# A change to a kernel

A Trainium2 kernel in raw Bass. Each change is traced through the code before it is run; then its result is given, and at the end why.

## The inputs

From the reference program:

~~~python
D_MODEL = 1024
BATCH = 1
SEQ = 1024
DEPTH = 1
DEC_BATCH = 8
DEC_SEQ = 4
PAST_LEN = 4096
PAGE_SIZE = 128
C_CONV = D_MODEL
CONV_WIDTH = 31
N_HEADS = 8
QK_NOPE = 128
QK_ROPE = 64
V_DIM = 128
Q_LORA = 384
KV_LORA = 256
ROPE_THETA = 10000.0
Q_BLOCK = 128
ATTN_SCALE = (QK_NOPE + QK_ROPE) ** -0.5
D_FF = 2816
FFN_CONV_WIDTH = 3
DN_ALPHA = (2.0 * DEPTH) ** 0.25
DN_BETA = (8.0 * DEPTH) ** -0.25
LN_EPS = 1e-5
RMS_EPS = 1e-6
SPLIT_Q = 2 * C_CONV
SPLIT_KV = SPLIT_Q + Q_LORA
SPLIT_KR = SPLIT_KV + KV_LORA
SPLIT_GATE = SPLIT_KR + QK_ROPE
IN_WIDTH = SPLIT_GATE + 2 * D_MODEL
POOL_NUM, POOL_DEN = 5, 4
kernel_name = 'hybrid_conformer_mla_convffn_deepnorm_step'
~~~

The reference program's inputs, by name, type and shape:

~~~text
x_prompt: float32 [1, 1024, 1024]
x_sample: float32 [8, 4, 1024]
cache_kv_latent: float32 [1, 320, 128, 256]
cache_k_rope: float32 [1, 320, 128, 64]
state_conv: float32 [1, 8, 30, 1024]
state_ffn_conv: float32 [1, 8, 2, 5632]
page_table: int32 [8, 32]
w_in: float32 [1, 1024, 4800]
b_in: float32 [1, 4800]
conv_dw_w: float32 [1, 31, 1024]
conv_dw_b: float32 [1, 1024]
conv_ln_g: float32 [1, 1024]
conv_ln_b: float32 [1, 1024]
w_conv_out: float32 [1, 1024, 1024]
q_norm_g: float32 [1, 384]
w_uq: float32 [1, 384, 1536]
kv_norm_g: float32 [1, 256]
w_uk: float32 [1, 256, 8, 128]
w_uv: float32 [1, 256, 8, 128]
w_mla_out: float32 [1, 1024, 1024]
w_mix_out: float32 [1, 1024, 1024]
ln1_g: float32 [1, 1024]
ln1_b: float32 [1, 1024]
w_up: float32 [1, 1024, 5632]
ffn_dw_w: float32 [1, 3, 5632]
ffn_dw_b: float32 [1, 5632]
w_down: float32 [1, 2816, 1024]
ln2_g: float32 [1, 1024]
ln2_b: float32 [1, 1024]
~~~

## The kernel

This version passes the check below. Parts that the changes do not touch are left out, as marked.

~~~python
from contextlib import ExitStack
import numpy as np
import concourse.bass as bass
from concourse import mybir
F32 = mybir.dt.float32
F32R = mybir.dt.float32r
BF16 = mybir.dt.bfloat16
I32 = mybir.dt.int32
ALU = mybir.AluOpType
ACT = mybir.ActivationFunctionType
AX = mybir.AxisListType
P = 128
D = 1024
S = 1024
NB, NT = 8, 4
# ... lines 16 to 19 left out
H = 8
DN, DR, DV = 128, 64, 128
# ... lines 22 to 25 left out
SCALE = (DN + DR) ** -0.5
# ... lines 27 to 30 left out
C_KR = C_KV + KL
C_G = C_KR + DR
# ... lines 33 to 40 left out
V_GA, V_GB, V_CB, V_LG, V_LB, V_QG, V_KG, V_FB = 22, 30, 38, 46, 54, 62, 65, 67
# ... lines 42 to 44 left out
def program(nc, A, O):
    ctx = ExitStack()
    with ctx:
# ... lines 48 to 110 left out
        pst = ctx.enter_context(nc.psum_tensor("pst", [P, 2, 512], F32))
# ... lines 112 to 137 left out
        orow = [at(f"orow{j}", [P, KL + DR], F32, (Z + 25344, Z + 29888)[j]) for j in range(2)]
# ... lines 139 to 163 left out
        HT = H * NT
# ... lines 165 to 167 left out
        ctb = [at(f"ct{g}", [P, 2, 512], F32, (R0 + 8192 + g * 4096, R0 + 16384 + g * 4096, A0 - 16384 + g * 4096)[g // 2 if g < 4 else 2])
               for g in range(8)]
        kt = [at(f"kt{p}", [P, 2, 2, P], F32, A0 + 16384 + p * 2048) for p in range(4)]
        kb = at("kb", [P, NTL, DR], F32, A0 + 32768)
# ... lines 172 to 174 left out
        selb = at("selb", [P, NB, HT], F32, A0 + 40960)
# ... lines 176 to 178 left out
        qc = [at(f"qc{j}", [P, 4, HT], F32, A0 + 49408 + j * 512) for j in range(2)]
# ... lines 180 to 185 left out
        nmb = at("nmb", [NB, HT], F32, A0 + 50880)
        dfb = at("dfb", [NB, 4, HT], F32, A0 + 51008)
        efb = at("efb", [NB, 4, HT], F32, A0 + 51520)
        tfb = at("tfb", [NB, 4, HT], F32, A0 + 52032)
        lfb = at("lfb", [NB, HT], F32, A0 + 52544)
        rfb = at("rfb", [NB, HT], F32, A0 + 52672)
        ffb = at("ffb", [NB, 4, HT], F32, A0 + 52800)
        qall = at("qall", [P, 3, NB, HT], F32, A0 + 55552)
        pn = at("pn", [NS, HT], F32, Z + 31904)
        sel = at("sel", [P, HT], F32, Z + 32032)
        kr8 = at("kr8", [NS, DR], F32, Z + 31904)
# ... lines 197 to 378 left out
        NG = FT // 2
        PAIRS = (NG - 1) // 2
# ... lines 381 to 424 left out
        part3 = lambda c: slice(c * CH, (c + 1) * CH)
# ... lines 426 to 461 left out
        def _(sp):
# ... lines 463 to 479 left out
            rows = [(0, row(A["b_in"][:, 0:C_KR])), (V_GA, row(A["b_in"][:, C_G:])),
# ... lines 481 to 483 left out
            for r, v in rows:
# ... lines 485 to 497 left out
            with sp.Fori(1, MT) as m:
# ... lines 499 to 527 left out
            with sp.Fori(1, MT // 2) as i:
# ... lines 529 to 535 left out
            HQ = DN + DR
            with sp.Fori(0, H // 2) as i:
# ... lines 538 to 596 left out
            def ffn_load(g, kind):
                n, ns = blk(g, kind)
                sp.wait_ge(lo_done, n + 1)
                if kind in (DOWN0, DOWN1):
                    cols = slice(0, D // 2) if kind == DOWN0 else slice(D // 2, D)
                    rows_ = slice(FT - 2, FT) if g == "last" else bass.ds(g[0] * 4 + 2 * g[1], 2)
                    dst = wraw[:, ns % RAW, :].rearrange("p (k c) -> p k c", k=2)
                    sp.dma_start(dst, w_dn_v[:, rows_, cols]).then_inc(raw_in[ns % RAW], 16)
                else:
                    t = kind in (GATE1, VAL1)
                    c = (P if t else 0) + (F if kind in (VAL0, VAL1) else 0)
                    cols = slice(c, c + P) if g == "first" else bass.ds(g[0] * (4 * P) + (c + 2 * P * (1 + g[1])), P)
# ... lines 609 to 611 left out
            with sp.Fori(0, PAIRS) as i:
# ... lines 613 to 638 left out
        def _(act):
# ... lines 640 to 747 left out
            def spread(c):
                act.wait_ge(cl_p, CP[f"b{c}"] + 1)
                part = slice(c * CH, (c + 1) * CH)
# ... lines 751 to 803 left out
            def latent_rows(ts):
                for t in ts:
# ... lines 806 to 810 left out
                    nc.scalar.activation(orow[j][0:n, :], pst[0:n, j, 0:KL + DR], ACT.Copy).then_inc(orow_r, 1)
# ... lines 812 to 815 left out
            def latent_rows_of_samples():
                for k in range(2):
                    nc.scalar.activation(cnr[:, k * P:(k + 1) * P], pst[0:NS, k, 320:320 + P], ACT.Copy)
                nc.scalar.activation(kr8[:, :], pst[0:NS, 0, 448:448 + DR], ACT.Copy).then_inc(orow_r, 1)
# ... lines 820 to 838 left out
            nc.scalar.activation(kr2[0:DR, :], zbuf[0:DR, 2, :], ACT.Copy).then_inc(rms_h, 1)
            nc.scalar.activation(kr2[DR:P, :], zbuf[0:DR, 2, :], ACT.Copy).then_inc(rms_h, 1)
# ... lines 841 to 858 left out
            nc.scalar.activation(krT[0:DR, :], zbuf[0:DR, 2, S:], ACT.Copy).then_inc(orow_r, 1)
            def cum(i):
                return i if i < 4 else 4 + 2 * (i - 4)
            def act_project(h, s, piece):
                if piece == "rope":
                    act.wait_ge(orow_r, 10)
                    act.wait_ge(qr_t, 3 * h + 3)
                    nc.scalar.activation(qr2[0:DR, :], qrf[0:DR, :], ACT.Copy).then_inc(proj_hi, 1)
# ... lines 867 to 930 left out
            with act.Fori(0, H // 2 - 1) as i:
# ... lines 932 to 936 left out
            def chunk_a(b, j, g):
                act.wait_ge(ct_done, 8 * b + (g + 1))
                nc.scalar.activation(ctb[g][:, 0, :], place(j, TURN[g])[:, 0, :], ACT.Copy).then_inc(ct_a, 1)
                if g // 2 in A_PAIR and g % 2 == 0:
                    nc.scalar.activation(kt[g // 2][:, :, :, :].rearrange("p c w n -> p (c w n)"), psx[0][:, 2, :], ACT.Copy
# ... lines 942 to 957 left out
            def act_sample(b, j, first=False, last=False):
# ... lines 959 to 966 left out
                for g in range(4, 8):
                    chunk_a(b, j, g)
                    if last and g in (4, 7):
                        act.wait_ge(spv_done, 2 * (NB - 1))
                        values_hi(range(g - 4, g) if g == 4 else range(4, MT), slice(0, EARLY))
# ... lines 972 to 979 left out
            with act.Fori(0, NB // 2 - 1) as i:
# ... lines 981 to 988 left out
            values_hi(range(MT - 1), slice(EARLY, S))
            act.wait_ge(cm_p, 3)
            nc.scalar.activation(olr[:, 0, :], psx[1][:, 0, 0:KL], ACT.Copy).then_inc(cm_a, 1)
            values_hi((MT - 1,), slice(EARLY, S))
            act.wait_ge(cm_p, 4)
            nc.scalar.activation(ol[:, 0, :, :].rearrange("p h (b t) -> p b h t", b=NB),
                                 pst[:, 0, 0:NB * HT].rearrange("p (b h t) -> p b h t", h=H, b=NB), ACT.Copy).then_inc(cm_a, 1)
# ... lines 996 to 1090 left out
            def act_ffn(g):
                for kind in kinds(g):
# ... lines 1093 to 1099 left out
                    f = slice(q + v * FT, q + v * FT + 1) if g == "first" else bass.ds(q + v * FT, 1)
# ... lines 1101 to 1119 left out
            with act.Fori(0, PAIRS) as i:
# ... lines 1121 to 1161 left out
        def _(pool):
# ... lines 1163 to 1227 left out
            with pool.Fori(0, H // 2) as i:
# ... lines 1229 to 1301 left out
            with pool.Fori(0, PAIRS) as i:
# ... lines 1303 to 1316 left out
        def _(dve):
# ... lines 1318 to 1330 left out
            with dve.Fori(0, MT // 2) as i:
                for s in range(2):
# ... lines 1333 to 1353 left out
                    rows = gs_ext[s][:, :, :]
                    windows = bass.AP(gs_ext[s], 0, [rows.ap[0], [HALO + NT, NB], [1, NT], [1, CW]])
# ... lines 1356 to 1447 left out
            nc.vector.tensor_tensor(qrt2[0:DR, :], zbuf[DR:P, 2, :], cs[DR:P, :], ALU.mult)
            nc.vector.tensor_tensor(zbuf[0:DR, 2, :], zbuf[0:DR, 2, :], cs[0:DR, :], ALU.mult).then_inc(rms_c, 1)
            dve.wait_ge(rms_c, 3)
            nc.vector.tensor_tensor(zbuf[0:DR, 2, :], zbuf[0:DR, 2, :], qrt2[0:DR, :], ALU.add).then_inc(rms_n, 1)
# ... lines 1452 to 1462 left out
            nc.vector.tensor_tensor(krl[0:DR, :], zbuf[0:DR, 2, :], kr2[0:DR, :].bitcast(F32), ALU.subtract)
            nc.vector.tensor_tensor(krl[DR:P, :], zbuf[0:DR, 2, :], kr2[0:DR, :].bitcast(F32), ALU.subtract
# ... lines 1465 to 1473 left out
            def dve_project(h, s, piece):
                if piece == "rope":
                    dve.wait_ge(proj_done, 2 * h + 1)
                    nc.vector.scalar_tensor_tensor(out=split(qrf[0:DR, :]), in0=psx[0][0:DR, :, 0:CH], scalar=SCALE,
                                                   in1=split(cs[0:DR, :]), op0=ALU.mult, op1=ALU.mult).then_inc(qr_t, 1)
                    nc.vector.scalar_tensor_tensor(out=split(qrt[0:DR, :]), in0=psx[0][DR:P, :, 0:CH], scalar=SCALE,
                                                   in1=split(cs[DR:P, :]), op0=ALU.mult, op1=ALU.mult).then_inc(free[0], 1)
                    dve.wait_ge(free[0], 6 * h + (U2[0] + 2))
                    nc.vector.tensor_tensor(qrf[0:DR, :], qrf[0:DR, :], qrt[0:DR, :], ALU.add).then_inc(qr_t, 1)
                    dve.wait_ge(qr_t, 3 * h + 2)
                    for r in (0, DR):
                        last = nc.vector.tensor_copy(qsr[r:r + DR, bass.ds(h, 1), :].rearrange("p o n -> p (o n)"),
                                                     qrf[0:DR, S:])
                    last.then_inc(qr_t, 1)
                elif piece == "rope_lo":
                    dve.wait_ge(proj_hi, 5 * h + 2 * s + 1)
                    nc.vector.tensor_tensor(qr2[DR:P, :], qrf[0:DR, :], qr2[0:DR, :].bitcast(F32), ALU.subtract
# ... lines 1491 to 1503 left out
            def dve_values(h, r):
                dve.wait_ge(proj_hi, 5 * h + (4 + r))
                rows = slice(2 * r, 2 * r + 2)
                for e in range(2):
                    last = nc.vector.tensor_tensor(vl[e][:, rows, :],
                                                   psx[r % 2][:, 2, :].rearrange("p (k e n) -> p e k n", k=2, e=2)[:, e, :, :],
                                                   vh[:, rows, e, :].bitcast(F32), ALU.subtract)
# ... lines 1511 to 1522 left out
            def dve_prob(h, q):
                for g in range(cum(q + 1) - cum(q)):
                    nb = min(4, q + 1 - 4 * g)
                    dve.wait_ge(pt_hi, 12 * h + (cum(q) + g + 1))
                    cols = slice((q % 2) * P, (q % 2 + 1) * P)
# ... lines 1528 to 1559 left out
            with dve.Fori(0, H // 2 - 1) as i:
# ... lines 1561 to 1568 left out
            for j in range(2):
                nc.vector.memset(qc[j][DR:P, 2, :], 0.0).then_inc(qc_done, 1)
                nc.vector.memset(qc[j][0:DR, 3, :], 0.0).then_inc(qc_done, 1)
            nc.vector.memset(krT[DR:P, :], 0.0).then_inc(qc_done, 1)
            nc.vector.memset(sn[:, :], NEG).then_inc(qc_done, 1)
            nc.vector.reduce_sum(sel[:, :], ident[:, :].rearrange("p (r q) -> p q r", q=HT), axis=AX.X).then_inc(ql_c, 1)
# ... lines 1575 to 1579 left out
            def queries(b, j):
                at_b = lambda x: x.rearrange("p o n -> p (o n)")
                nc.vector.tensor_copy(qc[j][:, 0:2, :], qall[:, 0:2, bass.ds(b, 1), :].rearrange("p k o n -> p k (o n)")
                                      ).then_inc(qc_done, 1)
                nc.vector.tensor_copy(qc[j][0:DR, 2, :], at_b(qall[0:DR, 2, bass.ds(b, 1), :])).then_inc(qc_done, 1)
                nc.vector.tensor_copy(qc[j][DR:P, 3, :], at_b(qall[DR:P, 2, bass.ds(b, 1), :])).then_inc(qc_done, 1)
            def chunk_v(b, j, g):
                dve.wait_ge(ct_done, 8 * b + (g + 1))
                nc.vector.tensor_copy(ctb[g][:, 1, :], place(j, TURN[g])[:, 1, :]).then_inc(ct_v, 1)
                if g // 2 in V_PAIR and g % 2 == 0:
                    nc.vector.tensor_copy(kt[g // 2][:, :, :, :].rearrange("p c w n -> p (c w n)"), psx[0][:, 2, :]
                                          ).then_inc(ct_v, 1)
            def new_scores(b, first):
# ... lines 1593 to 1595 left out
                nc.vector.tensor_tensor(sn[0:HT, :], W[0:HT, 256:256 + NS],
# ... lines 1597 to 1604 left out
            def prob_v(b, turned):
                dve.wait_ge(spt_done, b + 2)
                nc.vector.tensor_copy(px[:, 4:8, :].rearrange("p t q -> p (t q)"), turned[:, 1, :])
                nc.vector.tensor_copy(pn[:, :], W[0:NS, 288:288 + HT]).then_inc(spt_v, 1)
# ... lines 1609 to 1633 left out
            with dve.Fori(0, NB // 2 - 1) as i:
# ... lines 1635 to 1643 left out
            nc.vector.tensor_reduce(out=nmb[:, :], in_=maxes.rearrange("b (j q) -> b q j", q=HT), axis=AX.X, op=ALU.min
                                    ).then_inc(cm_v, 1)
            dve.wait_ge(cm_v, 2)
            over_groups = lambda x: x[:, :].unsqueeze(1).to_broadcast([NB, 4, HT])
            nc.vector.tensor_tensor(dfb[:, :, :], over_groups(nmb), maxes.rearrange("b (j q) -> b j q", q=HT), ALU.subtract
                                    ).then_inc(cm_v, 1)
            dve.wait_ge(cm_a, 1)
            nc.vector.tensor_tensor(tfb[:, :, :], efb[:, :, :], sums.rearrange("b (j q) -> b j q", q=HT), ALU.mult
# ... lines 1652 to 1662 left out
            over_q = lambda x: x.unsqueeze(2).to_broadcast([P, NB, HT])
            nc.vector.tensor_tensor(selb[:, :, :], sel[:, :].unsqueeze(1).to_broadcast([P, NB, HT]), over_q(fac[:, :]),
                                    ALU.mult).then_inc(cm_v, 1)
            def values_lo(ks, cols=slice(0, S)):
# ... lines 1667 to 1674 left out
            nc.vector.tensor_copy(ol[:, 1, :, :].rearrange("p h (b t) -> p b h t", b=NB),
                                  pst[:, 1, 0:NB * HT].rearrange("p (b h t) -> p b h t", h=H, b=NB)).then_inc(cm_v, 1)
# ... lines 1677 to 1847 left out
            with dve.Fori(0, PAIRS) as i:
# ... lines 1849 to 1876 left out
            def y_gain(t):
# ... lines 1878 to 1881 left out
                for h in range(2):
                    cols = slice(h * 512, (h + 1) * 512)
# ... lines 1884 to 1930 left out
        def _(pe):
# ... lines 1932 to 2030 left out
            with pe.Fori(CSUM, MT) as m:
# ... lines 2032 to 2083 left out
            def latent_rows(ts):
                for t in ts:
                    cols, j = slice(t * P, (t + 1) * P), t % 2
# ... lines 2087 to 2090 left out
                    last = nc.tensor.transpose(pst[:, j, KL:KL + DR], zbuf[0:DR, 2, cols], ident[0:DR, 0:DR])
                    if t >= 6:
                        last = nc.tensor.transpose(pst[0:NS, j, 320:320 + P], zbuf[:, j, S:], ident[:, :])
                    if t == 6:
                        last = nc.tensor.transpose(pst[0:NS, j, 448:448 + DR], zbuf[0:DR, 2, S:], ident[0:DR, 0:DR])
# ... lines 2096 to 2108 left out
            def project(q, wh, wl, k0, c):
                cols = slice(c * CH, (c + 1) * CH)
# ... lines 2111 to 2127 left out
            def pe_key(h, s):
                wh, wl = slot3(whi, N2 + 2 * s), slot3(wlo, N2 + 2 * s)
                pe.wait_ge(free[0], 6 * h + (U2[0] + 2))
                for c in range(2):
                    cols = slice(c * 512, (c + 1) * 512)
# ... lines 2133 to 2135 left out
            def pe_values(h, i2, r):
# ... lines 2137 to 2144 left out
                for t in (2 * r, 2 * r + 1):
                    cols = slice(t * P, (t + 1) * P)
# ... lines 2147 to 2149 left out
            def pe_scores(h, i):
# ... lines 2151 to 2155 left out
                cols = slice(i * P, (i + 1) * P)
                for c, (k0, k1) in enumerate(key_parts(i)):
                    ks, n = slice(k0, k1), k1 - k0
# ... lines 2159 to 2228 left out
            pe.sem_inc(pv_done, 1)
            pe_rope(0, 0)
            pe_query(0, 0)
            pe_key(0, 0)
            pe.wait_ge(orow_r, 9)
            for r in range(2):
                pe_values(0, 0, r)
            for h in range(2):
                pe_head(h, h, True, 0, first=True)
            with pe.Fori(1, H // 2 - 1) as i:
                for s in range(2):
                    pe_head(2 * i + s, s, True, i)
            pe_head(H - 2, 0, True, H // 2 - 1)
            pe_head(H - 1, 1, False, H // 2 - 1)
            pe.wait_ge(pt_lo, 12 * H + 2)
            pe.wait_ge(ql_r, 4)
            pe.wait_ge(free[0], U2[0] + 6 * H + 1)
            pe.wait_ge(free[1], U2[1] + 5 * H + 1)
            pe.wait_ge(o_read, 4 * H + 2)
            for half in range(2):
                for x in range(4):
                    h = 4 * half + x
                    last = nc.tensor.matmul(psx[0][x * NS:(x + 1) * NS, half, 0:KL], qsn[:, h, :],
                                            wukT[:, h, :, :].rearrange("p k n -> p (k n)"), start=True, stop=True)
            last.then_inc(ql_p, 1)
            pe.wait_ge(ql_r, 5)
            pe.wait_ge(ql_c, 3)
            for half in range(2):
                for k in range(2):
                    last = nc.tensor.transpose(pst[:, k, half * P:(half + 1) * P], qlr[:, half, k * P:(k + 1) * P], ident[:, :])
            last.then_inc(ql_p, 1)
            pe.wait_ge(ql_c, 4)
            pe.wait_ge(ql_r, 6)
            def head(b, j, first):
                if not first:
                    pe.wait_ge(or_done, b)
                dst = W[0:HT, 256:256 + NS]
                for k in range(2):
                    nc.tensor.matmul(dst, qc[j][:, k, :], cnT[:, k, :], start=k == 0, stop=False)
                nc.tensor.matmul(dst, qc[j][:, 2, :], krT[:, :], start=False, stop=True).then_inc(nw_done, 1)
            def turn(b, j, g, first, half):
                if g % 2 == 0:
                    pe.wait_ge(c_in_q[j][g // 2], 16 * half + 16)
                    pe.wait_ge(k_in[g // 2], 16 * b + 16)
                if g == 5:
                    if not first:
                        pe.wait_ge(spt_a, b)
                        pe.wait_ge(spt_v, b)
                elif g >= 2:
                    before = {2: 0, 3: 1, 4: 3, 6: 4, 7: 5}[g]
                    pe.wait_ge(ct_a, A_ALL * b + A_CHUNK[before])
                    pe.wait_ge(ct_v, V_ALL * b + V_CHUNK[before])
                elif not first:
                    pe.wait_ge(ct_a, A_ALL * b + (A_CHUNK[6 + g] - A_ALL))
                    pe.wait_ge(ct_v, V_ALL * b + (V_CHUNK[6 + g] - V_ALL))
                dst = place(j, TURN[g])
                for v in range(4):
                    for k in range(2):
                        last = nc.tensor.transpose(dst[:, k, v * P:(v + 1) * P], cb[j][:, 4 * g + v, k * P:(k + 1) * P],
                                                   ident[:, :])
                if g % 2 == 0:
                    pair = g // 2
                    if pair == 2:
                        pe.wait_ge(ct_v, V_ALL * b + V_PAIR[1])
                    elif pair:
                        pe.wait_ge(ct_a, A_ALL * b + A_PAIR[pair - 1])
                    elif not first:
                        pe.wait_ge(ct_a, A_ALL * b + (A_PAIR[3] - A_ALL))
                    for v in range(4):
                        t = 8 * pair + 2 * v
                        last = nc.tensor.transpose(psx[0][:, 2, v * P:(v + 1) * P],
                                                   kb[:, t:t + 2, :].rearrange("p t c -> p (t c)"), ident[:, :])
                last.then_inc(ct_done, 1)
            def scores(b, j, r, first=False):
                if r == 0:
                    pe.wait_ge(ct_a, A_ALL * b + A_CHUNK[3])
                    pe.wait_ge(ct_v, V_ALL * b + V_CHUNK[3])
                    pe.wait_ge(qc_done, 3 * b + 9)
                    if not first:
                        pe.wait_ge(ex_done, b)
                else:
                    pe.wait_ge(ct_a, A_ALL * b + A_ALL)
                    pe.wait_ge(ct_v, V_ALL * b + V_ALL)
                for step in range(4):
                    for x in range(4):
                        g = 4 * r + x
                        out = pst[x * HT:(x + 1) * HT, r, :]
                        if step < 2:
                            nc.tensor.matmul(out, qc[j][:, step, :], ctb[g][:, step, :], start=step == 0, stop=False)
                        else:
                            out = out.rearrange("q (w e n) -> q e w n", w=2, e=2)[:, step - 2, :, :]
                            last = nc.tensor.matmul(out, qc[j][:, step, :], kt[g // 2][:, g % 2, :, :], start=False,
                                                    stop=step == 3)
                last.then_inc(sc_done, 1)
            def prob_turn(b, turned):
                pe.wait_ge(ex_done, b + 1)
                for t in range(8):
                    nc.tensor.transpose(turned[:, t // 4, (t % 4) * P:(t % 4 + 1) * P], ex[:, t * P:(t + 1) * P],
                                        ident[:, :])
                nc.tensor.transpose(W[0:NS, 288:288 + P], ex[:, 1024:], ident[:, :]).then_inc(spt_done, 1)
            def values(b, j):
                pe.wait_ge(spt_a, b + 1)
                pe.wait_ge(spt_v, b + 1)
                for t in range(8):
                    for x in range(4):
                        last = nc.tensor.matmul(W[x * HT:(x + 1) * HT, 0:KL], px[:, t, x * HT:(x + 1) * HT],
                                                cb[j][:, 16 * (t // 4) + 4 * x + t % 4, :], start=t == 0,
                                                stop=t == 7 and x > 0)
                    if t == 3:
                        last.then_inc(spv_done, 1)
                nc.tensor.matmul(W[0:HT, 0:KL], pn[:, :], cnr[:, :], start=False, stop=True).then_inc(spv_done, 1)
            def pe_sample(b, j, half, first=False):
                turn(b, j, 0, first, half)
                if not first:
                    scores(b - 1, 1 - j, 1)
                turn(b, j, 1, first, half)
                turn(b, j, 2, first, half)
                turn(b, j, 3, first, half)
                if not first:
                    pe.wait_ge(ct_a, A_ALL * b + A_CHUNK[2])
                    pe.wait_ge(ct_v, V_ALL * b + V_CHUNK[2])
                    prob_turn(b - 1, place(j, 4))
                turn(b, j, 4, first, half)
                if not first:
                    values(b - 1, 1 - j)
                scores(b, j, 0, first)
                turn(b, j, 5, first, half)
                turn(b, j, 6, first, half)
                head(b, j, first)
                turn(b, j, 7, first, half)
            pe.sem_inc(spt_done, 1)
            pe_sample(0, 0, 0, first=True)
            with pe.Fori(0, NB // 2 - 1) as i:
                pe_sample(2 * i + 1, 1, i)
                pe_sample(2 * i + 2, 0, i + 1)
            pe_sample(NB - 1, 1, NB // 2 - 1)
            scores(NB - 1, 1, 1)
            def mla_hi(c, ks):
                for k in ks:
                    pe.wait_ge(vh_done, 2 * MT + 1 if c == 2 else k + 1)
                    for w in (whi, wlo):
                        nc.tensor.matmul(psx[0][:, c, 0:CH], slot3(w, N3)[:, k, :], vth[:, k, part3(c)],
                                         start=k == 0 and w is whi, stop=False)
            def mla_lo(cs_, ks):
                for k in ks:
                    pe.wait_ge(vl_done, max(MT // 2 + 1 if 2 in cs_ else 0, k + (1 if k < MT // 2 else 2)))
                    for c in cs_:
                        last = nc.tensor.matmul(psx[0][:, c, 0:CH], slot3(whi, N3)[:, k, :], vtl[:, k, part3(c)],
                                                start=False, stop=k == KT - 1)
                return last
            pe.wait_ge(lo_done, N3 + RAW + 1)
            mla_hi(0, range(KT))
            prob_turn(NB - 1, psx[1])
            pe.wait_ge(cm_v, 1)
            nc.tensor.transpose(pst[0:NB, 0, 0:P], nmg[:, :], ident[:, :])
            nc.tensor.transpose(pst[0:NB, 0, P:2 * P], ltg[:, :], ident[:, :]).then_inc(cm_p, 1)
            values(NB - 1, 1)
            pe.wait_ge(cm_v, 7)
            nc.tensor.transpose(pst[:, 1, 0:NB], ffb[:, :, :].rearrange("b j q -> b (j q)"), ident[0:NB, 0:NB]).then_inc(cm_p, 1)
            mla_hi(1, range(0, 3))
            pe.wait_ge(cm_v, 9)
            pe.wait_ge(or_done, NB)
            for half in range(2):
                for x in range(4):
                    b = 4 * half + x
                    last = nc.tensor.matmul(psx[1][x * HT:(x + 1) * HT, half, 0:KL], selb[:, b, :], orw[:, b, :],
                                            start=True, stop=True)
            last.then_inc(cm_p, 1)
            mla_hi(1, range(3, 5))
            pe.wait_ge(cm_a, 2)
            pe.wait_ge(cm_v, 10)
            for half in range(2):
                for k in range(2):
                    last = nc.tensor.transpose(pst[:, k, half * P:(half + 1) * P], olr[:, half, k * P:(k + 1) * P], ident[:, :])
            last.then_inc(cm_p, 1)
            mla_hi(1, range(5, 7))
# ... lines 2405 to 2447 left out
                                                start=(k == 0 and x is hi_x and w is wh), stop=(k == KT - 1 and w is wl))
                return last
            def token_sums(c):
                pe.wait_ge(l1_v, VS[f"a{c}"])
                if c == 0:
                    pe.wait_ge(pf_r, 2)
                if c == 2:
                    pe.wait_ge(l1_v, VS["y07"])
                step(f"t{c}", nc.tensor.matmul(pst[:, c % 2, 0:CH], ones[:, :], stat[:, part3(c)], start=True, stop=True))
            for m in range(MT - 1):
                weighed(N4 + m, f"mix{m}", mgh, mgl, ml_done if m == 0 else None)
                if m == 0:
                    state_rows()
            m = MT - 1
            pe.wait_ge(lo_done, N4 + m + RAW + 1)
            j = ready(f"mix{m}")
            for c in range(3):
                third(N4 + m, j, c, mgh, mgl, range(0, 5))
                if c:
                    token_sums(c - 1)
                last = third(N4 + m, j, c, mgh, mgl, range(5, KT))
                if c < 2:
                    step(f"m{c}", last)
                else:
                    last.then_inc(w_used, 1)
            def first_up():
                blocks = [blk("first", kind) for kind in (GATE0, VAL0)]
                for c in range(3):
                    for k in range(KT):
                        pe.wait_ge(l1_s, AS[f"h{c}{k}"])
                        for v, (n, ns) in enumerate(blocks):
                            if c == 0 and k == 0:
                                pe.wait_ge(lo_done, n + (RAW + 1))
                                pe.wait_ge(free[v], acc5("first", (GATE0, VAL0)[v], v) + 1)
                            for p_, w in enumerate((slot3(whi, ns), slot3(wlo, ns))):
                                nc.tensor.matmul(psx[v][:, c, 0:CH], w[:, k, :], x1h[:, k, part3(c)],
                                                 start=k == 0 and p_ == 0, stop=False)
                    if c == 0:
                        token_sums(2)
                    for v, (n, ns) in enumerate(blocks):
                        for k in range(KT):
                            if v == 0:
                                if k % 2:
                                    pe.wait_ge(l1_g, GS[f"l{c}{k}"])
                                else:
                                    pe.wait_ge(l1_v, VS[f"l{c}{k}"])
                            last = nc.tensor.matmul(psx[v][:, c, 0:CH], slot3(whi, ns)[:, k, :], x1l[:, k, part3(c)],
                                                    start=False, stop=k == KT - 1)
                        if c == 2:
                            last.then_inc(w_used, 1)
            def up(g, kind):
                n, ns = blk(g, kind)
                v = 1 if kind in (VAL0, VAL1) else 0
                pe.wait_ge(lo_done, n + (RAW + 1))
                pe.wait_ge(free[v], acc5(g, kind, v) + 1)
                product(ns, v, x1h, x1l)
            def down(g, kind):
                n, ns = blk(g, kind)
                wh, wl = (x[:, ns % HL, :].rearrange("p (k c) -> p k c", k=2) for x in (whi, wlo))
                p_ = 0 if g == "last" else g[1]
                j2 = 2 * (NG - 1) if g == "last" else 4 * g[0] + 2 * g[1]
                pe.wait_ge(lo_done, n + (RAW + 1))
                for mm in range(4):
                    q = mm % 2
                    pe.wait_ge(free[q], acc5(g, kind, q, mm) + 1)
                    cols = slice(mm * P, (mm + 1) * P)
                    for k in range(2):
                        if mm == 0 and kind == DOWN0:
                            pe.wait_ge(fl_done, j2 + (k + 2))
                        for w, x in ((wh, fh[p_]), (wh, fl[p_]), (wl, fh[p_])):
                            for c in range(3):
                                last = nc.tensor.matmul(psx[q][:, c, 0:CH], w[:, k, cols], x[:, k, c * CH:(c + 1) * CH],
                                                        start=k == 0 and w is wh and x is fh[p_],
                                                        stop=k == 1 and w is wl)
                    last.then_inc(dn_done if mm < 3 else w_used, 1)
            def pe_ffn(g):
                for kind in kinds(g):
                    if kind in (DOWN0, DOWN1):
                        down(g, kind)
                    elif g != "first" or kind in (GATE1, VAL1):
                        up(g, kind)
            first_up()
            pe_ffn("first")
            with pe.Fori(0, PAIRS) as i:
                for s in range(2):
                    pe_ffn((i, s))
            def y_tile(t):
                n = P if t < 8 else NS
                pe.wait_ge(dl_add, MT * (y_third(t) + 1))
                v = y_last(t)
                if v in Y_SCALED:
                    pe.wait_ge(y_n, v + 1)
                elif v is not None:
                    pe.wait_ge(y_v, YV[f"a{v}"])
                for m in range(MT):
                    last = nc.tensor.transpose(y_half(t, n, m // 4)[:, (m % 4) * P:(m % 4 + 1) * P],
                                               res[:, m, t * P:t * P + n], ident[:, :])
                last.then_inc(y_t, 1)
            def state_rows_out(*rs):
                for r in rs:
                    if r >= 2:
                        pe.wait_ge(kf_r, r - 1)
                    for v in range(4):
                        last = nc.tensor.transpose(pst[0:FK, r % 2, v * P:(v + 1) * P], kf[:, 4 * r + v, :], ident[:, :])
                    last.then_inc(kf_t, 1)
            pe.wait_ge(pf_r, 2)
            for q in range(2):
                pe.wait_ge(free[q], acc5("last", DOWN0, q) + 1)
            j2 = 2 * (NG - 1)
            for i in range(3 * MT):
                c, m = divmod(i, MT)
                n, ns = blk("last", DOWN1 if m >= MT // 2 else DOWN0)
                wh, wl = (x[:, ns % HL, :].rearrange("p (k c) -> p k c", k=2) for x in (whi, wlo))
                cols = slice(m % 4 * P, (m % 4 + 1) * P)
                if i in (0, MT // 2):
                    pe.wait_ge(lo_done, n + (RAW + 1))
                if i >= 4:
                    pe.wait_ge(dl_add, i - 3)
                for k in range(2):
                    if i == 0:
                        pe.wait_ge(fl_done, j2 + (k + 2))
                    for w, x in ((wh, fh[0]), (wh, fl[0]), (wl, fh[0])):
                        last = nc.tensor.matmul(last_acc(i), w[:, k, cols], x[:, k, part3(c)],
                                                start=k == 0 and w is wh and x is fh[0], stop=k == 1 and w is wl)
                last.then_inc(dn_done, 1)
                if i in (9, 12, 17, 19, 21):
                    y_tile((9, 12, 17, 19, 21).index(i))
            y_tile(5)
            y_tile(6)
            y_tile(7)
            pe.wait_ge(se_set, 2 * FT)
            pe.wait_ge(y_v, YV["a4"])
            state_rows_out(0, 1)
            y_tile(8)
            state_rows_out(*range(2, FT // 2))
_INS = ["x_prompt", "x_sample", "cache_kv_latent", "cache_k_rope", "state_conv", "state_ffn_conv", "page_table",
        "w_in", "b_in", "conv_dw_w", "conv_dw_b", "conv_ln_g", "conv_ln_b", "w_conv_out", "q_norm_g", "w_uq",
        "kv_norm_g", "w_uk", "w_uv", "w_mla_out", "w_mix_out", "ln1_g", "ln1_b", "w_up", "ffn_dw_w", "ffn_dw_b",
        "w_down", "ln2_g", "ln2_b"]
_OUTS = [("y_p", (1, S, D)), ("y_s", (NB, NT, D)), ("ckv_p", (1, 1, S, KL)), ("kr_p", (1, 1, S, DR)),
         ("conv_p", (1, 1, CW - 1, D)), ("ffn_p", (1, 1, FW - 1, 2 * F)), ("ckv_s", (1, NB, NT, KL)),
         ("kr_s", (1, NB, NT, DR)), ("conv_s", (1, NB, CW - 1, D)), ("ffn_s", (1, NB, FW - 1, 2 * F))]
def constants():
    inv = (np.float32(1.0) / np.power(np.float32(10000.0), np.arange(0, DR, 2, dtype=np.float32) / np.float32(DR)))
    pos = np.concatenate([np.arange(S), np.tile(PAST + np.arange(NT), NB)]).astype(np.float32)
    ang = (pos[None, :] * inv.astype(np.float32)[:, None]).astype(np.float64)
    cos, sin = np.cos(ang).astype(np.float32), np.sin(ang).astype(np.float32)
    rope = np.concatenate([cos, cos, -sin, sin], 0)
    mask = np.where(np.arange(P)[None, :] > np.arange(P)[:, None], NEG, 0.0).astype(np.float32)
    new = np.full((NS, NB, H, NT), NEG, np.float32)
    for b in range(NB):
        for t in range(NT):
            new[b * NT:b * NT + t + 1, b, :, t] = 0.0
    a = np.arange(P)[:, None] % 4
    part = 4 * a + np.arange(4)[None, :]
    return {"c_ident": np.eye(P, dtype=np.float32), "c_mask": mask, "c_rope": rope,
            "c_new": np.ascontiguousarray(new.reshape(NS, NB, H * NT).T), "c_part": part.astype(np.float32)}
def kernel(**inputs):
    import concourse.bacc as _bacc
    from concourse.bass_utils import run_bass_kernel_spmd as _run
    nc = _bacc.Bacc("TRN2", target_bir_lowering=False, num_devices=1)
    arrays, ins, outs = {}, {}, {}
    for name, a in [(n, inputs[n]) for n in _INS] + list(constants().items()):
        if name == "page_table":
            a = np.repeat(np.asarray(a).T, 4, axis=0)
        a = np.ascontiguousarray(a)
        arrays[f"in_{name}"] = a
# ... lines 2615 to 2620 left out
~~~

## The check

Each version is built for the chip and then run in the instruction-level simulator with its race detector on. The run must end, and the outputs must be finite and agree with the reference within bounds. A version can fail by a data race, a semaphore race, a deadlock, NaN or inf, wrong values, a read of memory that it has not written, or a refusal by the build. The simulator fills memory that was never written with NaN and refuses most reads of bytes that still belong to an earlier tile. The race detector takes semaphore waits and drains, with what follows from them, as order. Queue order serves between TensorE's matmuls and transposes, except in the row-tile case below; on another engine it does not order a compute instruction's write after an earlier compute instruction's read, whatever the distance. It also counts as data races, when nothing orders them, two engines on one PSUM bank and 32-partition quadrant, reads included; two matmuls from different row tiles of one tiling mode into one bank and quadrant; and two Pool instructions in which different Q7 cores both read or both write the same 16 partitions, the cores being counted from each operand's start partition. A wait on an engine's compute instruction covers its earlier compute instructions. Most reads of SBUF or PSUM bytes last written under another tensor's name are refused, padding included.

## Change 1, to the kernel above

~~~diff
--- before.py
+++ after.py
@@ -2309,16 +2309,17 @@
                 else:
                     pe.wait_ge(ct_a, A_ALL * b + A_ALL)
                     pe.wait_ge(ct_v, V_ALL * b + V_ALL)
-                for step in range(4):
+                for step in range(2):
                     for x in range(4):
-                        g = 4 * r + x
-                        out = pst[x * HT:(x + 1) * HT, r, :]
-                        if step < 2:
-                            nc.tensor.matmul(out, qc[j][:, step, :], ctb[g][:, step, :], start=step == 0, stop=False)
-                        else:
-                            out = out.rearrange("q (w e n) -> q e w n", w=2, e=2)[:, step - 2, :, :]
-                            last = nc.tensor.matmul(out, qc[j][:, step, :], kt[g // 2][:, g % 2, :, :], start=False,
-                                                    stop=step == 3)
+                        nc.tensor.matmul(pst[x * HT:(x + 1) * HT, r, :], qc[j][:, step, :], ctb[4 * r + x][:, step, :],
+                                         start=step == 0, stop=False)
+                for x in range(4):
+                    g = 4 * r + x
+                    out = pst[x * HT:(x + 1) * HT, r, :].rearrange("q (w e n) -> q e w n", w=2, e=2)
+                    for e in range(2):
+                        rows = slice(e * DR, (e + 1) * DR)
+                        last = nc.tensor.matmul(out[:, e, :, :], qc[j][rows, 2 + e, :], kt[g // 2][rows, g % 2, :, :],
+                                                start=False, stop=True)
                 last.then_inc(sc_done, 1)
             def prob_turn(b, turned):
                 pe.wait_ge(ex_done, b + 1)
~~~

### Trace

1. The diff has one hunk, inside `scores(b, j, r, first)` on the TensorE queue.
 - The loop `for step in range(4)` becomes `range(2)`. It holds only the latent matmuls, with the same operands: `qc[j][:, step, :]`, `ctb[4 * r + x][:, step, :]`, out `pst[x * HT:(x + 1) * HT, r, :]`.
 - The rope matmuls move to a second loop over `x`, with `e` innermost. They read `qc[j][rows, 2 + e, :]` and `kt[g // 2][rows, g % 2, :, :]`, with `rows` 0:64 for e=0 and 64:128 for e=1. They used to read all 128 rows.
 - Their flags change: `stop=step == 3` becomes `stop=True` for both halves.
 - `last.then_inc(sc_done, 1)` stays, and so do all the waits at the top. No allocation changes.

2. Shapes. HT = H * NT = 32. `pst` is [P, 2, 512] F32, so index r selects 2048 bytes, one whole bank. For x = 0, 1, 2, 3 the output partitions are 0:32, 32:64, 64:96 and 96:128, one quadrant each. The rearrange `"q (w e n) -> q e w n"` with w=2, e=2 gives n=128. e=0 therefore owns columns 0:128 and 256:384, and e=1 owns 128:256 and 384:512. The moving operand is [64, 2, 128], 256 elements. The output slice is [32, 2, 128]. The stationary operand is [64, 32]. Shapes agree and N=256 is under 512.

3. Do the halved operands give the same numbers? `kt` is the copy of `psx[0][:, 2, :]`, which holds transposes of `kb[:, t:t + 2, :]` flattened as `(t c)`. Rows 0:64 are the rope channels of the even tile and rows 64:128 those of the odd one. `queries` writes `qc[j][0:DR, 2, :]` and `qc[j][DR:P, 3, :]`. The other halves are zeroed by `nc.vector.memset(qc[j][DR:P, 2, :], 0.0)` and `memset(qc[j][0:DR, 3, :], 0.0)`. In the old product the zero half contributed nothing. The new e=0 product uses rows 0:64 of slot 2 and e=1 uses rows 64:128 of slot 3, which are exactly the nonzero halves. Values agree.

4. Are the bytes written before the read? The new reads are subsets of the old ones. For r=0 they need kt[0] and kt[1], for r=1 kt[2] and kt[3]. The waits `A_CHUNK[3]`, `V_CHUNK[3]` and `qc_done >= 3 * b + 9` for r=0, and `A_ALL`, `V_ALL` for r=1, are unchanged. The matmuls that read ctb and kt are still followed by the same `sc_done` increment. The memsets remain needed by `head`, which reads `qc[j][:, 2, :]` over 128 rows, and they are still present. Nothing is lost here.

5. Accumulation bits. Step 0 has `start=True` over all 512 columns of quadrant x, bank r. That clears and then sets every column of that quadrant. Step 1 adds. The rope matmuls have `start=False` and find the bits set, so they add to their own columns. The four x groups lie in four quadrants, and a later x's start does not clear an earlier quadrant. Is `stop=True` on e=0 harmful to e=1? The Trainium skill's PSUM page says the last flag has no observable effect on hardware, and the two halves have disjoint columns anyway. This closes.

6. Operand legality. Both operands of e=1 start at partition 64, and those of e=0 at partition 0. TensorE row tiles start at 0/32/64/96, with the column tile set by the output's start partition. A 64-row operand at 64 and an output at 32x are both at permitted starts. Nothing is misaligned.

7. Which tile does each rope matmul run on? Before, all of them had K=128, so every matmul covered all rows of the array and only the column tile varied with x. Now e=0 contracts over array rows 0:64 and e=1 over rows 64:128. With the output at 32x, the positions are (0, 32x) and (64, 32x). Both have 64 rows and 32 columns, hence the same tiling mode and two different row tiles.

8. Where do those two write? Trace b=0, r=0, x=0, g=0:
 - e=0: stationary `qc[0][0:64, 2, :]`, output `pst[0:32, 0, ...]`, columns 0:128 and 256:384.
 - e=1: stationary `qc[0][64:128, 3, :]`, output `pst[0:32, 0, ...]`, columns 128:256 and 384:512.
 Both go to pst bank 0, quadrant 0. The columns are disjoint, but is that enough? The Trainium skill's PSUM page says that two TensorE writes from different row tiles of one tiling mode into one bank and quadrant raise the collision error, because such matmuls run concurrently. The resource is the bank in a partition, not the column. The stated check counts this pair as a data race too.

9. Does anything order the pair? Between e=0 and e=1 in `for e in range(2)` there is no `pe.wait_ge`, no drain and no instruction other than the weight load for e=1. The only increment is `last.then_inc(sc_done, 1)`, after x=3, e=1. Queue order serves between TensorE matmuls except across row tiles of one tiling mode in one bank and quadrant, and this pair is such a pair. The in-order completion that the tensor-engine page describes does not keep their streams from overlapping in time. No order exists.

10. Other trips. x=1: e=0 and e=1 meet in quadrant 1 of bank 0, and likewise for x=2 and x=3. Neighbours x=0, e=1 and x=1, e=0 are in different quadrants, so that pair is harmless. A middle trip, b=3, r=1, x=2, g=6, writes `pst[64:96, 1, ...]` from both row tiles. The last call, `scores(NB - 1, 1, 1)`, does the same in all four quadrants of bank 1. The first meeting is `scores(b, j, 0, first)` in `pe_sample(0, 0, 0, first=True)`.

11. Do the old lines avoid it? The removed form used `qc[j][:, step, :]` with zero halves over 128 rows, which put both halves on the one full-height row tile. The zero padding kept the pair within queue order, and the change drops that property for the score matmuls.

12. Remaining places. Semaphore counts are untouched: `sc_done` still gets one increment per call. No wait moved, so no deadlock or semaphore race follows. No fresh memory is read.

13. Weighing. Values, bits, waits and operand starts all close. The row-tile conflict on pst bank r, quadrant x, between the adjacent e=0 and e=1 matmuls does not close. It does not hang on a particular schedule, since nothing separates the two instructions, and it recurs in every score call. A data race report on the first sample's scores is forecast.

Verdict before the run: it fails with a data race (chance of passing: 4 in 100).

### Result

The version failed with a data race.

~~~text
PsumBankConflict: PSUM bank conflict (core 0): PE WRITE(pst) and the earlier PE WRITE(pst) both use PSUM bank 6, partitions 0-31, and nothing orders them: the earlier instruction is PE instruction #5633 and engine PE is only synchronized with PE instructions through #5612. PSUM collision: two Tensor Engine matmuls from different row tiles (stationary operands at SBUF partitions 0 and 64, tiling mode 64x32) write the same PSUM bank quadrant (partitions 0-31 and 0-31) without ordering. The PE array runs different row tiles of one tiling mode concurrently; on trn2 this is NRT error 1004 (PSUM_COLLISION) at 4 or more fp32 columns per matmul and silently wrong sums at 1-2 columns.
Prior Instruction I-10652 :  PE Matmult out=[dt.float32@pst_set:[[1024, 32], [256, 2], [1, 128]]] in=[dt.float32@kt0_151_set:[[512, 64], [1, 256]], dt.float32@qc0_163_set+64:[[128, 64], [1, 32]]] start_tensor_calc=False stop_tensor_calc=True tile_size=(64, 32) tile_position=(0, 0) 
Current Instruction I-10653 :  PE Matmult out=[dt.float32@pst_set+128:[[1024, 32], [256, 2], [1, 128]]] in=[dt.float32@kt0_151_set+32768:[[512, 64], [1, 256]], dt.float32@qc0_163_set+8288:[[128, 64], [1, 32]]] start_tensor_calc=False stop_tensor_calc=True tile_size=(64, 32) tile_position=(64, 0) 
~~~

## Trying a fix

Step 9 of the trace found this fault. I-10652 is the x=0, e=0 matmul at position (0, 0), I-10653 its e=1 partner at (64, 0). Both write bank 6, partitions 0-31, and PE is synchronized only through #5612, before #5633. A completion wait must separate the halves.

~~~diff
--- before.py
+++ after.py
@@ -110,4 +110,5 @@
         psx = [ctx.enter_context(nc.psum_tensor(f"ps{n}", [P, 3, 512], F32)) for n in "ab"]
         pst = ctx.enter_context(nc.psum_tensor("pst", [P, 2, 512], F32))
+        rope_half = ctx.enter_context(nc.semaphore())
         def acc(j):
             return psx[j % 2][:, :, 0:CH]
@@ -2314,11 +2315,14 @@
                         nc.tensor.matmul(pst[x * HT:(x + 1) * HT, r, :], qc[j][:, step, :], ctb[4 * r + x][:, step, :],
                                          start=step == 0, stop=False)
-                for x in range(4):
-                    g = 4 * r + x
-                    out = pst[x * HT:(x + 1) * HT, r, :].rearrange("q (w e n) -> q e w n", w=2, e=2)
-                    for e in range(2):
-                        rows = slice(e * DR, (e + 1) * DR)
+                for e in range(2):
+                    rows = slice(e * DR, (e + 1) * DR)
+                    for x in range(4):
+                        g = 4 * r + x
+                        out = pst[x * HT:(x + 1) * HT, r, :].rearrange("q (w e n) -> q e w n", w=2, e=2)
                         last = nc.tensor.matmul(out[:, e, :, :], qc[j][rows, 2 + e, :], kt[g // 2][rows, g % 2, :, :],
                                                 start=False, stop=True)
+                    if e == 0:
+                        last.then_inc(rope_half, 1)
+                        pe.wait_ge(rope_half, 2 * b + (r + 1))
                 last.then_inc(sc_done, 1)
             def prob_turn(b, turned):
~~~

All four e=0 matmuls finish before any e=1 matmul starts. Calls run in the order 2b + r, so the count after each is 2b + r + 1, and the next increment follows the wait in PE order. The next call's wait also covers the earlier e=1 half. The 64-row operands stay, and sc_done keeps its count. The main risk is the extra semaphore: its allocation form and the room left for it rest on left-out lines. Chance of passing: 87 in 100.

The patched version stopped with an error in the simulator.

~~~text
RuntimeError: I-10658: start=False matmul into pst outside an open accumulation group in that PSUM bank (none started, already stopped, or the data belongs to another group): missing start=True?
~~~

### A second try, on top of the first

The run reports no collision on pst; it stops at a second fault that the first one hid and that the first patch left in. I-10658 is a `start=False` matmul into pst outside an open group. Step 0 opens the group of bank r and quadrant x with `start=step == 0`, and step 1 keeps it open. The rope matmul of e=0 then carries `stop=True`, which ends it. The e=1 matmul to the same bank and quadrant follows with `start=False`, so it most likely is I-10658. Step 5 of the trace looked only at the chip's bits and passed the flag. The kernel before the change stopped with `stop=step == 3`, on its e=1 matmuls alone. Those columns differ from e=0's, yet that form passed, so a stop on e=1 suffices. `start=True` there would clear bits.

~~~diff
--- before.py
+++ after.py
@@ -2321,5 +2321,5 @@
                         out = pst[x * HT:(x + 1) * HT, r, :].rearrange("q (w e n) -> q e w n", w=2, e=2)
                         last = nc.tensor.matmul(out[:, e, :, :], qc[j][rows, 2 + e, :], kt[g // 2][rows, g % 2, :, :],
-                                                start=False, stop=True)
+                                                start=False, stop=e == 1)
                     if e == 0:
                         last.then_inc(rope_half, 1)
~~~

Each quadrant's group now runs from step 0 through e=0 and ends at e=1, the same flag sequence as in the passing kernel. The wait on rope_half stays between the halves, and its count 2b + r + 1 is unchanged. What remains is whether later calls, inside the loop over i, keep that count in step, and whether the 64-row matmuls meet another rule. Both look sound from the printed lines. Chance of passing: 91 in 100.

The patched version passed the check.

The run confirms both patches together: no collision on `pst` and no refused flag; the patched version was not run on a chip. The wait cures the fault and keeps the 64-row matmuls, but gives up any overlap of the two row tiles, in different quadrants too. "A completion wait must separate the halves" is too strong: the check also takes a drain as order. That I-10658 is an e=1 matmul stays an inference. The semaphore's allocation form, which rested on left-out lines, was accepted.

## Why change 1 failed

The first rule is in the Trainium skill's PSUM page: different row tiles of one tiling mode may not write one bank and quadrant unordered. Before the change, zeroed halves of `qc` let both rope matmuls contract over all 128 rows, on one full-height row tile, where queue order serves.

The runs showed a second fault. In the simulator the `start=False` matmuls here need an accumulation group still open in their bank and quadrant. The change's `stop=True` on the e=0 matmul closed that group before the e=1 matmul, although their columns differ. The old `stop=step == 3` closed it only at the last of the four steps.

On a chip the first fault does harm: each matmul writes 256 fp32 columns, above the 4 at which the page gives error 1004. The second would not, since the page says that the last flag has no observable effect. The second patch therefore only satisfies the simulator's rule; the wait of the first patch is what removes the fault that a chip would meet. No chip run was made.

The trace in hindsight. Steps 7 to 9 decided it, and they hold. The result settles the doubt in step 8 whether disjoint columns suffice: they do not. The pairs at other x, r and b are not named by the message.

Step 5 closed too early. Its account of `stop=True` holds for the chip's bits, but the check also follows whether a group is open, and refused the flag once the collision was gone. Step 13, which counts the bits among what closes, shares that gap.

One clause of step 4 is too wide: of slots 2 and 3 of `qc`, `head` reads only slot 2, so it needs the memset of `qc[j][DR:P, 2, :]` but not that of `qc[j][0:DR, 3, :]`. In the patched version no printed line reads rows 0:64 of slot 3, so that memset serves no printed read there. Step 4 also leans on `A_CHUNK`, `V_CHUNK`, `A_ALL` and `V_ALL`, whose values are left out; the operands it covers are subsets of the old ones under the same waits.

To carry over. When a matmul padded with zeros over 128 rows is split into row slices at different start partitions, check whether the pieces write one PSUM bank and quadrant with no wait or drain between them, because disjoint columns and queue order do not protect different row tiles of one tiling mode. Check too that no piece carries the stop flag while a later `start=False` matmul of the group still goes into that bank and quadrant, because the simulator can refuse that matmul, as it did here.
